# A change to a kernel

A Trainium2 kernel in Tile. Each change is traced through the code before it is run; then its result is given, and at the end why.

## The inputs

From the reference program:

~~~python
D_MODEL = 1024
BATCH = 1
SEQ = 1024
DEPTH = 4
N_MIXERS = 3
EPS = 1e-6
N_GLA = (DEPTH + 2) // 3
N_SGU = (DEPTH + 1) // 3
N_FOX = DEPTH // 3
GLA_HEADS = 4
GLA_DK = D_MODEL // (2 * GLA_HEADS)
GLA_DV = D_MODEL // GLA_HEADS
GLA_KD = GLA_HEADS * GLA_DK
GLA_VD = GLA_HEADS * GLA_DV
GLA_RANK = 16
GLA_NORMALIZER = 16.0
GLA_CHUNK = 64
GLA_IN = 2 * GLA_KD + 2 * GLA_VD + GLA_RANK
SGU_WIDTH = D_MODEL
SGU_GROUPS = 4
SGU_GDIM = SGU_WIDTH // SGU_GROUPS
SGU_CHUNK = 128
SGU_IN = 3 * SGU_WIDTH
FOX_HEADS = 16
FOX_DH = 64
FOX_AD = FOX_HEADS * FOX_DH
FOX_BLOCK = 128
FOX_IN = 4 * FOX_AD + FOX_HEADS
FORGET_BIAS_INIT = 2.0
kernel_name = "hybrid_gla_sgu_fox_trunk"
_drawn_inputs = setup_inputs
def setup_inputs(seed: int = 0) -> dict:
    key = jax.random.key(seed)
    ks = jax.random.split(key, 32)
    D = D_MODEL
    nrm = lambda k, shape, s: jax.random.normal(k, shape, jnp.float32) * s
    return {
        "x": nrm(ks[0], (BATCH, SEQ, D), 1.0),
        "c": nrm(ks[1], (BATCH, D), 1.0),
        "norm_pre_g": 1.0 + nrm(ks[2], (DEPTH, D), 0.1),
        "norm_post_g": 1.0 + nrm(ks[3], (DEPTH, D), 0.1),
        "w_mod": nrm(ks[4], (DEPTH, D, 3 * D), D ** -0.5),
        "b_mod": nrm(ks[5], (DEPTH, 3 * D), 0.01),
        "gla_w_in": nrm(ks[6], (N_GLA, D, GLA_IN), D ** -0.5),
        "gla_w_a2": nrm(ks[7], (N_GLA, GLA_RANK, GLA_KD), GLA_RANK ** -0.5),
        "gla_b_a": nrm(ks[8], (N_GLA, GLA_KD), 0.1),
        "gla_g_head": 1.0 + nrm(ks[9], (N_GLA, GLA_HEADS, GLA_DV), 0.1),
        "gla_w_out": nrm(ks[10], (N_GLA, GLA_VD, D), GLA_VD ** -0.5),
        "sgu_w_in": nrm(ks[11], (N_SGU, D, SGU_IN), D ** -0.5),
        "sgu_ln_g": 1.0 + nrm(ks[12], (N_SGU, SGU_WIDTH), 0.1),
        "sgu_ln_b": nrm(ks[13], (N_SGU, SGU_WIDTH), 0.1),
        "sgu_w_s": nrm(ks[14], (N_SGU, SGU_GROUPS, SGU_CHUNK, SGU_CHUNK), SGU_CHUNK ** -0.5),
        "sgu_b_s": 1.0 + nrm(ks[15], (N_SGU, SGU_GROUPS, SGU_CHUNK), 0.1),
        "sgu_w_out": nrm(ks[16], (N_SGU, SGU_WIDTH, D), SGU_WIDTH ** -0.5),
        "fox_w_in": nrm(ks[17], (N_FOX, D, FOX_IN), D ** -0.5),
        "fox_b_f": FORGET_BIAS_INIT + nrm(ks[18], (N_FOX, FOX_HEADS), 0.1),
        "fox_g_q": 1.0 + nrm(ks[19], (N_FOX, FOX_DH), 0.1),
        "fox_g_k": 1.0 + nrm(ks[20], (N_FOX, FOX_DH), 0.1),
        "fox_w_out": nrm(ks[21], (N_FOX, FOX_AD, D), FOX_AD ** -0.5),
    }
def setup_inputs(seed=0):
    import zlib
    import numpy as np
    out = dict(_drawn_inputs(seed))
    spreads = {}
    factors = {'fox_b_f': 25.896, 'fox_g_q': 2.889, 'fox_g_k': 2.991}
    for name, (base, spread) in spreads.items():
        noise = np.random.default_rng([zlib.crc32(name.encode()), seed]).standard_normal(out[name].shape)
        drawn = base * np.exp(spread * noise) if base else spread * noise
        out[name] = __import__('jax').numpy.asarray(drawn.astype(out[name].dtype))
    for name, factor in factors.items():
        out[name] = (out[name] * factor).astype(out[name].dtype)
    return out
~~~

## The kernel

This version passes the check below.

~~~python
from contextlib import ExitStack
import concourse.bass as bass
import concourse.tile as tile
from concourse import mybir
from concourse.masks import make_identity
from concourse._compat import with_exitstack
F32 = mybir.dt.float32
F32R = mybir.dt.float32r
U32 = mybir.dt.uint32
AF = mybir.ActivationFunctionType
ALU = mybir.AluOpType
AX = mybir.AxisListType
P = 128
SEQ = 1024
D = 1024
NT = SEQ // P
KT = D // P
EPS = 1e-6
BIG = 1.0e30
GLA_H, GLA_DK, GLA_DV = 4, 128, 256
LEVELS = (64, 32, 16, 8, 4, 2, 1)
FOX_H, FOX_DH = 16, 64
class Trunk:
    def __init__(self, ctx, tc, a, out, layers):
        self.tc, self.nc, self.a, self.out, self.layers = tc, tc.nc, a, out, layers
        PS = bass.MemoryType.PSUM
        pool = lambda name, bufs, **kw: ctx.enter_context(tc.tile_pool(name=name, bufs=bufs, **kw))
        self.cp = pool("const", 1)
        self.hp = pool("hp", 1)
        self.wp = pool("wp", 8)
        self.sp = pool("sp", 32)
        self.tp = pool("tp", 2)
        self.mp = pool("mp", 4)
        self.pj = pool("pj", 3, space=PS)
        self.pm = pool("pm", 3, space=PS)
        self.pb = pool("pb", 2, space=PS)
        self.dp = pool("dp", 1, space=bass.MemoryType.DRAM)
        self.n = 0
        self.bg = []
        self.wseq, self.wdone, self.wnext = [], [], 0
    def nm(self, s):
        self.n += 1
        return f"{s}_{self.n}"
    def s2(self, shape, dt=F32):
        return self.sp.tile([P] + shape, dt, tag="s2", name=self.nm("s2"))
    def s2f(self, shape, dt=F32):
        return self.sp.tile([P] + shape, dt, tag="s2", name=self.nm("s2"))
    def small(self, shape, dt=F32, tag="sm", bufs=None):
        return self.mp.tile([P] + shape, dt, tag=tag, name=self.nm(tag), bufs=bufs)
    def ps(self, tag="pj"):
        p = {"pj": self.pj, "pm": self.pm, "pb": self.pb}[tag]
        return p.tile([P, 512], F32, tag=tag, name=self.nm(tag))
    def setup(self):
        nc, cp, a = self.nc, self.cp, self.a
        self.ident = cp.tile([P, P], F32, name="ident")
        make_identity(nc, self.ident)
        self.ones = cp.tile([P, P], F32, name="ones")
        nc.vector.memset(self.ones, 1.0)
        self.half = cp.tile([P, 8], F32, name="neghalf")
        nc.vector.memset(self.half, -0.5)
        self.junk = cp.tile([P, 256], mybir.dt.bfloat16, name="junk")
        L = a["norm_pre_g"].shape[0]
        rows = cp.tile([P, P], F32, name="rows")
        nc.vector.memset(rows, 0.0)
        n = 0
        self.vcol = {}
        def put(key, ap, cnt):
            nonlocal n
            nc.sync.dma_start(out=rows[n:n + cnt, 0:ap.shape[1]], in_=ap)
            self.vcol[key] = n
            n += cnt
        put("c", a["c"].rearrange("b (k p) -> (b k) p", p=P), KT)
        put("gpre", a["norm_pre_g"].rearrange("l (k p) -> (l k) p", p=P), L * KT)
        put("ghead", a["gla_g_head"].rearrange("l h (k p) -> (l h k) p", p=P), 2 * 8)
        put("ba", a["gla_b_a"].rearrange("l (k p) -> (l k) p", p=P), 2 * 4)
        self.vcol["gq"] = n
        nc.sync.dma_start(out=rows[n:n + 1, 0:64], in_=a["fox_g_q"])
        nc.sync.dma_start(out=rows[n:n + 1, 64:128], in_=a["fox_g_q"])
        self.vcol["gk"] = n + 1
        nc.sync.dma_start(out=rows[n + 1:n + 2, 0:64], in_=a["fox_g_k"])
        nc.sync.dma_start(out=rows[n + 1:n + 2, 64:128], in_=a["fox_g_k"])
        n += 2
        put("bf", a["fox_b_f"], 1)
        pt = self.ps("pm")
        nc.tensor.transpose(pt[:, 0:P], rows, self.ident)
        self.vec = cp.tile([P, P], F32, name="vec")
        nc.vector.tensor_copy(self.vec, pt[:, 0:P])
        c0 = self.vcol["c"]
        th = cp.tile([P, KT], F32, name="cth")
        nc.scalar.activation(th, self.vec[:, c0:c0 + KT], AF.Tanh, scale=0.5)
        nc.vector.scalar_tensor_tensor(th, th, 1.0, self.vec[:, c0:c0 + KT], op0=ALU.add, op1=ALU.mult)
        self.cond = cp.tile([P, KT], F32, name="cond")
        nc.vector.tensor_scalar(self.cond, th, 0.5, None, op0=ALU.mult)
        g0 = self.vcol["ghead"]
        self.ghalf = cp.tile([P, 16], F32, name="ghalf")
        nc.vector.tensor_scalar(self.ghalf, self.vec[:, g0:g0 + 16], 0.5, None, op0=ALU.mult)
        self.lmask = cp.tile([P, len(LEVELS), 64], U32, name="lmask")
        mf = self.s2([len(LEVELS), 64])
        nc.vector.memset(mf, 1.0)
        for li, s in enumerate(LEVELS):
            nb = 64 // s
            v = mf[:, li, :].rearrange("p (b s) -> p b s", s=s)
            nc.gpsimd.affine_select(out=v, in_=v, pattern=[[-2 * s, nb], [0, s]], compare_op=ALU.is_ge,
                                    fill=0.0, base=0, channel_multiplier=1)
            nc.gpsimd.affine_select(out=v, in_=v, pattern=[[2 * s, nb], [0, s]], compare_op=ALU.is_ge,
                                    fill=0.0, base=s - 1, channel_multiplier=-1)
        nc.vector.tensor_copy(self.lmask, mf)
        self.hTh = self.hp.tile([P, KT, SEQ], F32R, name="hTh")
        self.hTl = self.hp.tile([P, KT, SEQ], F32R, name="hTl")
        self.xd = [self.dp.tile([SEQ, D], F32, name=f"xd{i}") for i in range(max(1, len(self.layers) - 1))]
        self.yd = [self.dp.tile([SEQ, D], F32, name=f"yd{i}") for i in range(len(self.layers))]
        self.G = [None] * 4
        self.SH = [None] * 4
        self.gg = [None] * 4
    def mod_pieces(self, l, cols, eng, wide=False):
        nc, a = self.nc, self.a
        if cols[0] < 4:
            self.G[l] = self.cp.tile([P, KT], F32, name=f"G{l}")
            self.SH[l] = self.cp.tile([P, KT], F32, name=f"SH{l}")
        else:
            self.gg[l] = self.cp.tile([P, D], F32, tag="gg", name=f"gg{l}", bufs=1)
        G, SH, gg = self.G[l], self.SH[l], self.gg[l]
        pieces = []
        def col(j):
            st = {}
            def begin():
                acc = self.sp.tile([P, 512], F32, tag="md", name=self.nm("md"), bufs=3)
                nc.gpsimd.memset(acc, 0.0)
                nc.sync.dma_start(out=acc[0:1, :], in_=a["b_mod"][l:l + 1, j * 512:(j + 1) * 512])
                st["acc"] = acc
            def step(kp):
                w = [self.s2([512]) if wide else self.sp.tile([P, 512], F32, tag="md", name=self.nm("md"), bufs=3)
                     for _ in range(2)]
                for i in range(2):
                    kt = 2 * kp + i
                    nc.sync.dma_start(out=w[i], in_=a["w_mod"][l, kt * P:(kt + 1) * P, j * 512:(j + 1) * 512])
                    e = eng[j % len(eng)]
                    e.scalar_tensor_tensor(st["acc"], w[i], self.cond[:, kt:kt + 1], st["acc"],
                                           op0=ALU.mult, op1=ALU.add)
            def finish():
                acc = st["acc"]
                if j < 4:
                    pt = self.ps("pm")
                    for i in range(4):
                        nc.tensor.matmul(pt[:, i:i + 1], acc[:, i * P:(i + 1) * P], self.ones[:, 0:1],
                                         start=True, stop=True)
                    k0 = (j % 2) * 4
                    if j < 2:
                        nc.vector.tensor_copy(SH[:, k0:k0 + 4], pt[:, 0:4])
                    else:
                        g0 = self.vcol["gpre"] + l * KT + k0
                        nc.vector.scalar_tensor_tensor(G[:, k0:k0 + 4], pt[:, 0:4], 1.0, self.vec[:, g0:g0 + 4],
                                                       op0=ALU.add, op1=ALU.mult)
                else:
                    cs = (j - 4) * 512
                    gp = self.s2([512])
                    nc.sync.dma_start(out=gp, in_=a["norm_post_g"][l:l + 1, cs:cs + 512].partition_broadcast(P))
                    pt = self.ps("pm")
                    nc.tensor.matmul(pt, self.ones, acc, start=True, stop=True)
                    nc.vector.tensor_tensor(gg[:, cs:cs + 512], pt, gp, op=ALU.mult)
            pieces.append(lambda: (begin(), step(0)))
            for kp in range(1, 4):
                pieces.append((lambda kp: lambda: (step(kp), finish() if kp == 3 else None))(kp))
        for j in cols:
            col(j)
        return pieces
    def background(self, n):
        for _ in range(min(n, len(self.bg))):
            self.bg.pop(0)()
    def load_w(self, srcs):
        nc = self.nc
        ncol = sum(s.shape[1] for s in srcs)
        parts = []
        for p4 in range(2):
            raw = self.wp.tile([P, 4, ncol], F32, tag="wraw", name=self.nm("wraw"), bufs=2)
            c = 0
            for s in srcs:
                w = s.shape[1]
                nc.sync.dma_start(out=raw[:, :, c:c + w],
                                  in_=s[p4 * 512:(p4 + 1) * 512, :].rearrange("(k p) n -> p k n", p=P))
                c += w
            hi = self.wp.tile([P, 4, ncol], F32R, tag="whl", name=self.nm("whi"))
            lo = self.wp.tile([P, 4, ncol], F32R, tag="whl", name=self.nm("wlo"))
            nc.scalar.copy(hi, raw)
            nc.gpsimd.tensor_tensor(lo, raw, hi.bitcast(F32), op=ALU.subtract)
            parts.append((hi, lo))
        return lambda kt: (parts[kt // 4][0][:, kt % 4, :], parts[kt // 4][1][:, kt % 4, :])
    def plan(self, srcs):
        self.wseq.append(srcs)
    def getw(self):
        while len(self.wdone) < min(self.wnext + 2, len(self.wseq)):
            self.wdone.append(self.load_w(self.wseq[len(self.wdone)]))
        w = self.wdone[self.wnext]
        self.wnext += 1
        return w
    def mm3(self, ps, lh, ll, rh, rl, first, last):
        nc = self.nc
        nc.tensor.matmul(ps, lh, rh, start=first, stop=False)
        nc.tensor.matmul(ps, lh, rl, start=False, stop=False)
        nc.tensor.matmul(ps, ll, rh, start=False, stop=last)
    def proj_tok(self, w, t, ncol, c0=0):
        ps = self.ps("pj")
        ts = slice(t * P, (t + 1) * P)
        for kt in range(KT):
            wh, wl = w(kt)
            self.mm3(ps[:, 0:ncol], self.hTh[:, kt, ts], self.hTl[:, kt, ts],
                     wh[:, c0:c0 + ncol], wl[:, c0:c0 + ncol], kt == 0, kt == KT - 1)
        return ps
    def proj_feat(self, w, c0, hf):
        ps = self.ps("pj")
        ts = slice(hf * 512, (hf + 1) * 512)
        for kt in range(KT):
            wh, wl = w(kt)
            self.mm3(ps, wh[:, c0:c0 + P], wl[:, c0:c0 + P], self.hTh[:, kt, ts], self.hTl[:, kt, ts],
                     kt == 0, kt == KT - 1)
        return ps
    def rsq(self, ss, n, scale, bias=EPS):
        nc = self.nc
        r = self.small([n], tag=f"r{n}")
        nc.gpsimd.tensor_scalar(r, ss, scale, bias, op0=ALU.mult, op1=ALU.add)
        nc.gpsimd.tensor_tensor(r, r, self.half[:, 0:1].to_broadcast([P, n]) if n > 8 else self.half[:, 0:n], op=ALU.pow)
        return r
    def entry_a(self, t, xt):
        nc = self.nc
        ss = self.small([1], tag="ss1")
        xn = self.tp.tile([P, D], F32, tag="x", name=self.nm("xn"), bufs=3)
        nc.scalar.activation(xn, xt, AF.Square, accum_out=ss)
        r = self.rsq(ss, 1, 1.0 / D)
        nc.vector.tensor_scalar(xn, xt, r, None, op0=ALU.mult)
        pts = []
        for k4 in range(2):
            pt = self.ps("pm")
            for i in range(4):
                kt = k4 * 4 + i
                nc.tensor.transpose(pt[:, i * P:(i + 1) * P], xn[:, kt * P:(kt + 1) * P], self.ident)
            pts.append(pt)
        return pts
    def entry_b(self, l, t, k4, src, h32):
        nc = self.nc
        G, SH = self.G[l], self.SH[l]
        ks, ts = slice(k4 * 4, (k4 + 1) * 4), slice(t * P, (t + 1) * P)
        for i in range(4):
            kt = k4 * 4 + i
            if i < 2:
                nc.vector.tensor_scalar(h32[:, i, :], src[:, i * P:(i + 1) * P], G[:, kt:kt + 1], SH[:, kt:kt + 1],
                                        op0=ALU.mult, op1=ALU.add)
            else:
                nc.scalar.activation(h32[:, i, :], src[:, i * P:(i + 1) * P], AF.Identity, scale=G[:, kt:kt + 1],
                                     bias=SH[:, kt:kt + 1])
        hi = self.hTh[:, ks, ts]
        nc.scalar.copy(hi, h32)
        e = nc.vector if k4 else nc.gpsimd
        e.tensor_tensor(self.hTl[:, ks, ts], h32, hi.bitcast(F32), op=ALU.subtract)
    def entry(self, l, t, xt):
        for k4, pt in enumerate(self.entry_a(t, xt)):
            self.entry_b(l, t, k4, pt, self.s2([4, P]))
    def plan_out(self, w_out):
        for _ in range(2):
            for cb in range(4):
                self.plan([w_out[:, cb * 256:(cb + 1) * 256]])
    def out_proj(self, li, l, x_src):
        nc = self.nc
        nxt = self.layers[li + 1] if li + 1 < len(self.layers) else None
        for hf in range(2):
            o = [[self.s2([512]) for _ in range(2)] for _ in range(4)]
            ss = [self.small([4], tag="so4", bufs=8) for _ in range(4)]
            for cb in range(4):
                w = self.getw()
                for t in range(4):
                    ps = self.proj_tok(w, hf * 4 + t, 256)
                    nc.vector.tensor_tensor(o[t][cb // 2][:, (cb % 2) * 256:(cb % 2) * 256 + 256], ps[:, 0:256],
                                            self.gg[l][:, cb * 256:(cb + 1) * 256], op=ALU.mult)
                    nc.scalar.activation(self.junk, ps[:, 0:256], AF.Square, accum_out=ss[t][:, cb:cb + 1])
                self.background(1)
            for t in range(4):
                tt = hf * 4 + t
                xt = self.tp.tile([P, D], F32, tag="x", name=self.nm("x"), bufs=3)
                nc.sync.dma_start(out=xt, in_=x_src[tt * P:(tt + 1) * P, :])
                s1 = self.small([1], tag="ss1")
                nc.vector.reduce_sum(s1, ss[t], axis=AX.X)
                r = self.rsq(s1, 1, 1.0 / D)
                for c in range(2):
                    cs = slice(c * 512, (c + 1) * 512)
                    nc.vector.scalar_tensor_tensor(xt[:, cs], o[t][c], r, xt[:, cs], op0=ALU.mult, op1=ALU.add)
                dst = self.out if nxt is None else self.xd[li]
                nc.sync.dma_start(out=dst[tt * P:(tt + 1) * P, :], in_=xt)
                if nxt is not None:
                    self.entry(nxt, tt, xt)
    def split_feat(self, li, kept):
        nc = self.nc
        for hf in range(2):
            ts = slice(hf * 512, (hf + 1) * 512)
            for kt in range(KT):
                if kt in kept:
                    y = kept[kt][hf]
                else:
                    y = self.s2([512])
                    nc.sync.dma_start(out=y, in_=self.yd[li][kt * P:(kt + 1) * P, ts])
                nc.scalar.copy(self.hTh[:, kt, ts], y)
                e = nc.vector if kt % 2 else nc.gpsimd
                e.tensor_tensor(self.hTl[:, kt, ts], y, self.hTh[:, kt, ts].bitcast(F32), op=ALU.subtract)
    def split_tok(self, li, kept, yscale):
        nc = self.nc
        for t in range(NT):
            ts = slice(t * P, (t + 1) * P)
            ya, yb = self.s2([512]), self.s2([256])
            nc.sync.dma_start(out=ya, in_=self.yd[li][ts, 0:512])
            nc.sync.dma_start(out=yb, in_=self.yd[li][ts, 512:768])
            for k4 in range(2):
                pt = self.ps("pm")
                for i in range(4):
                    kt = k4 * 4 + i
                    if kt < 4:
                        src = ya[:, kt * P:(kt + 1) * P]
                    elif kt < 6:
                        src = yb[:, (kt - 4) * P:(kt - 3) * P]
                    else:
                        src = kept[t // 2][:, t % 2, (kt - 6) * P:(kt - 5) * P]
                    nc.tensor.transpose(pt[:, i * P:(i + 1) * P], src, self.ident)
                ks = slice(k4 * 4, k4 * 4 + 4)
                y32 = self.s2([4, P])
                nc.vector.tensor_tensor(y32, pt.rearrange("p (k t) -> p k t", t=P),
                                        yscale[:, ks].unsqueeze(2).to_broadcast([P, 4, P]), op=ALU.mult)
                nc.scalar.copy(self.hTh[:, ks, ts], y32)
                nc.gpsimd.tensor_tensor(self.hTl[:, ks, ts], y32, self.hTh[:, ks, ts].bitcast(F32), op=ALU.subtract)
    def gla(self, li, l, x_src):
        nc, a = self.nc, self.a
        j = l // 3
        w_in, w_out = a["gla_w_in"][j], a["gla_w_out"][j]
        QO, KO, VO, ZO, AO = 0, 512, 1024, 2048, 3072
        wa2 = self.s2([512])[0:16]
        nc.sync.dma_start(out=wa2, in_=a["gla_w_a2"][j])
        alT = [self.s2([512])[0:16] for _ in range(2)]
        q, k, v, b, o, r = {}, {}, {}, {}, {}, {}
        def plan_v(h):
            self.plan([w_in[:, VO + h * 256:VO + (h + 1) * 256]] + ([w_in[:, AO:AO + 16]] if h == 0 else []))
        def plan_qk(h):
            self.plan([w_in[:, QO + h * P:QO + (h + 1) * P], w_in[:, KO + h * P:KO + (h + 1) * P]])
        def plan_z(h):
            self.plan([w_in[:, ZO + h * 256:ZO + (h + 1) * 256]])
        def do_v(h, w, hf):
            ncol = 272 if h == 0 else 256
            if h == 0:
                al = self.small([4, 16], tag="al")
            for t in range(hf * 4, hf * 4 + 4):
                ps = self.proj_tok(w, t, ncol)
                if t % 2 == 0:
                    v[h, t // 2] = self.s2([2, 256])
                nc.scalar.copy(v[h, t // 2][:, t % 2, :], ps[:, 0:256])
                if h == 0:
                    nc.vector.tensor_copy(al[:, t % 4, :], ps[:, 256:272])
            if h == 0:
                pt = self.ps("pm")
                for t in range(4):
                    nc.tensor.transpose(pt[0:16, t * P:(t + 1) * P], al[:, t, :], self.ident)
                nc.vector.tensor_copy(alT[hf], pt[0:16, :])
        def do_qk(h, w, hf):
            ps = self.proj_feat(w, 0, hf)
            q[h, hf] = self.s2([512])
            nc.scalar.activation(q[h, hf], ps, AF.Copy, scale=GLA_DK ** -0.5)
            ps = self.proj_feat(w, P, hf)
            k[h, hf] = self.s2([512])
            nc.vector.tensor_copy(k[h, hf], ps)
        def decay(h, hf):
            ba = self.vec[:, self.vcol["ba"] + j * 4 + h:self.vcol["ba"] + j * 4 + h + 1]
            ps = self.ps("pm")
            nc.tensor.matmul(ps, wa2[:, h * P:(h + 1) * P], alT[hf], start=True, stop=True)
            t1 = self.s2([512])
            nc.scalar.activation(t1, ps, AF.Abs, bias=ba)
            mn = self.s2([512])
            nc.vector.tensor_scalar(mn, ps, ba, 0.0, op0=ALU.add, op1=ALU.min)
            nc.scalar.activation(t1, t1, AF.Exp, scale=-1.0)
            nc.scalar.activation(t1, t1, AF.Ln, bias=1.0)
            nc.vector.tensor_tensor(mn, mn, t1, op=ALU.subtract)
            b[h, hf] = self.s2([512])
            for c in range(4):
                cs = slice(c * P, (c + 1) * P)
                nc.vector.tensor_tensor_scan(b[h, hf][:, cs], self.ones, mn[:, cs], 0.0, op0=ALU.mult, op1=ALU.add)
        IS = 1.0 / 16.0
        state = {}
        def mix(h, hf):
            qh, kh, bh = q[h, hf], k[h, hf], b[h, hf]
            b3 = bh.rearrange("p (c t) -> p c t", t=P)
            qe = self.s2([512])
            nc.scalar.activation(qe, bh, AF.Exp, scale=IS)
            ebl = self.small([4], tag="ebl")
            nc.vector.tensor_copy(ebl, qe.rearrange("p (c t) -> p c t", t=P)[:, :, P - 1])
            nc.gpsimd.tensor_tensor(qe, qe, qh, op=ALU.mult)
            qk = self.s2([512])
            nc.gpsimd.tensor_tensor(qk, qh, kh, op=ALU.mult)
            pa = self.ps("pm")
            for c in range(4):
                nc.tensor.matmul(pa[:, c:c + 1], qk[:, c * P:(c + 1) * P], self.ones[:, 0:1], start=True, stop=True)
            a0 = self.small([4], tag="a0")
            nc.vector.tensor_copy(a0, pa[:, 0:4])
            ke = self.s2([512])
            k3 = ke.rearrange("p (c t) -> p c t", t=P)
            nc.vector.tensor_tensor(k3, b3[:, :, P - 1:P].to_broadcast([P, 4, P]), b3, op=ALU.subtract)
            nc.scalar.activation(ke, ke, AF.Exp, scale=IS)
            nc.gpsimd.tensor_tensor(ke, ke, kh, op=ALU.mult)
            pt = self.ps("pm")
            for c in range(4):
                nc.tensor.transpose(pt[:, c * P:(c + 1) * P], ke[:, c * P:(c + 1) * P], self.ident)
            keT = self.s2([4, P])
            nc.scalar.copy(keT.rearrange("p c d -> p (c d)"), pt)
            ets = []
            for s in LEVELS:
                et = self.s2([512])
                view = lambda ap: ap.rearrange("p (n s) -> p n s", s=2 * s)
                ev, bv, qv, kv = view(et), view(bh), view(qh), view(kh)
                nb = 512 // (2 * s)
                ref = bv[:, :, s - 1:s].to_broadcast([P, nb, s])
                nc.vector.tensor_tensor(ev[:, :, s:], bv[:, :, s:], ref, op=ALU.subtract)
                if s > 1:
                    nc.vector.tensor_tensor(ev[:, :, 0:s], ref, bv[:, :, 0:s], op=ALU.subtract)
                    nc.scalar.activation(et, et, AF.Exp, scale=IS)
                    nc.gpsimd.tensor_tensor(ev[:, :, 0:s], ev[:, :, 0:s], kv[:, :, 0:s], op=ALU.mult)
                else:
                    nc.scalar.activation(ev[:, :, 1:2], ev[:, :, 1:2], AF.Exp, scale=IS)
                nc.vector.tensor_tensor(ev[:, :, s:], ev[:, :, s:], qv[:, :, s:], op=ALU.mult)
                ets.append(et)
            for cp in range(2):
                at = self.tp.tile([P, 2, P], F32, tag="at", name=self.nm("at"), bufs=2)
                for i in range(2):
                    lp = self.ps("pb")
                    c0 = (cp * 2 + i) * P
                    for n, s in enumerate(LEVELS):
                        et = ets[n]
                        lhs = et if s > 1 else kh
                        nc.tensor.matmul(lp[:, n * 64:(n + 1) * 64], lhs[:, c0:c0 + P],
                                         et[:, c0:c0 + P].rearrange("p (n s) -> p n s", s=2 * s)[:, :, s:],
                                         start=True, stop=True)
                    nc.vector.tensor_scalar(at[:, i, :], self.ident, a0[:, cp * 2 + i:cp * 2 + i + 1], None, op0=ALU.mult)
                    for n, s in enumerate(LEVELS):
                        nc.vector.copy_predicated(
                            at[:, i, :].rearrange("p (n s) -> p n s", s=2 * s)[:, :, s:],
                            self.lmask[:, n, :].rearrange("p (n s) -> p n s", s=s),
                            lp[:, n * 64:(n + 1) * 64].rearrange("p (n s) -> p n s", s=s))
                oo = v[h, hf * 2 + cp]
                o[h, hf * 2 + cp] = oo
                if cp == 0:
                    ss = self.small([4], tag="ss4")
                for i in range(2):
                    c = cp * 2 + i
                    cg = hf * 4 + c
                    vt = v[h, cg // 2][:, cg % 2, :]
                    po = self.ps("pm")
                    if cg > 0:
                        nc.tensor.matmul(po[:, 0:256], qe[:, c * P:(c + 1) * P], state[h], start=True, stop=False)
                    nc.tensor.matmul(po[:, 0:256], at[:, i, :], vt, start=cg == 0, stop=True)
                    if cg < NT - 1:
                        pu = self.ps("pm")
                        nc.tensor.matmul(pu[:, 0:256], keT[:, c, :], vt, start=True, stop=True)
                        sn = self.tp.tile([P, 256], F32, tag="st", name=self.nm("st"), bufs=2)
                        if cg == 0:
                            nc.vector.tensor_copy(sn, pu[:, 0:256])
                        else:
                            nc.vector.scalar_tensor_tensor(sn, state[h], ebl[:, c:c + 1], pu[:, 0:256],
                                                           op0=ALU.mult, op1=ALU.add)
                        state[h] = sn
                    nc.scalar.copy(oo[:, i, :], po[:, 0:256])
                    nc.scalar.activation(self.junk[:, 0:256], oo[:, i, :], AF.Square, accum_out=ss[:, c:c + 1])
            r[h, hf] = self.rsq(ss, 4, 1.0 / GLA_DV)
        def gate(h):
            w = self.getw()
            for t in range(NT):
                ps = self.proj_tok(w, t, 256)
                if t % 2 == 0:
                    th = self.s2([2, 256])
                self.silu2(th[:, t % 2, :], ps[:, 0:256])
                oo = o[h, t // 2][:, t % 2, :]
                nc.vector.scalar_tensor_tensor(oo, oo, r[h, t // 4][:, t % 4:t % 4 + 1], th[:, t % 2, :],
                                               op0=ALU.mult, op1=ALU.mult)
                if t % 2 == 1 and h < GLA_H - 1:
                    nc.sync.dma_start(
                        out=self.yd[li][(t - 1) * P:(t + 1) * P, h * 256:(h + 1) * 256].rearrange("(i p) n -> p i n", p=P),
                        in_=o[h, t // 2])
            self.background(2)
        plan_v(0)
        plan_qk(0)
        for h in range(GLA_H):
            if h + 1 < GLA_H:
                plan_v(h + 1)
                plan_qk(h + 1)
            if h < 2:
                plan_z(h)
        plan_z(2)
        plan_z(3)
        self.plan_out(w_out)
        wv, wq = self.getw(), self.getw()
        for hf in range(2):
            do_v(0, wv, hf)
            do_qk(0, wq, hf)
            decay(0, hf)
        for h in range(GLA_H):
            n = h + 1
            if n < GLA_H:
                w = self.getw()
                for hf in range(2):
                    do_v(n, w, hf)
                self.background(2)
            mix(h, 0)
            if n < GLA_H:
                w = self.getw()
                for hf in range(2):
                    do_qk(n, w, hf)
                    decay(n, hf)
                self.background(2)
            mix(h, 1)
            if h < 2:
                gate(h)
        gate(2)
        gate(3)
        g0 = j * 8
        self.split_tok(li, [o[3, i] for i in range(4)], self.ghalf[:, g0:g0 + 8])
        self.out_proj(li, l, x_src)
    def sgu(self, li, l, x_src):
        nc, a = self.nc, self.a
        j = l // 3
        w_in, w_out = a["sgu_w_in"][j], a["sgu_w_out"][j]
        wm = self.s2([4, P])
        nc.sync.dma_start(out=wm, in_=a["sgu_w_s"][j].rearrange("g t s -> t g s"))
        nc.gpsimd.affine_select(out=wm, in_=wm, pattern=[[0, 4], [-1, P]], compare_op=ALU.is_ge, fill=0.0, base=0,
                                channel_multiplier=1)
        wsT = self.s2([4, P])
        pt = self.ps("pm")
        for g in range(4):
            nc.tensor.transpose(pt[:, g * P:(g + 1) * P], wm[:, g, :], self.ident)
        nc.scalar.copy(wsT.rearrange("p g t -> p (g t)"), pt)
        lg, lb = [self.s2([512]) for _ in range(2)], [self.s2([512]) for _ in range(2)]
        for c in range(2):
            cs = slice(c * 512, (c + 1) * 512)
            nc.sync.dma_start(out=lg[c], in_=a["sgu_ln_g"][j:j + 1, cs].partition_broadcast(P))
            nc.sync.dma_start(out=lb[c], in_=a["sgu_ln_b"][j:j + 1, cs].partition_broadcast(P))
        v = [[self.s2([512]) for _ in range(2)] for _ in range(NT)]
        st = [self.small([2, 6], tag="bn", bufs=NT) for _ in range(NT)]
        def do_v(g, w, t):
            ps = self.proj_tok(w, t, 256)
            nc.scalar.activation(v[t][g // 2][:, (g % 2) * 256:(g % 2) * 256 + 256], ps[:, 0:256], AF.Gelu_apprx_tanh)
            if g % 2 == 1:
                nc.vector.bn_stats(st[t][:, g // 2, :], v[t][g // 2])
        def norm(t):
            mv = self.small([2], tag="mv")
            nc.vector.bn_aggr(mv, st[t])
            r = self.rsq(mv[:, 1:2], 1, 1.0)
            for c in range(2):
                nc.vector.tensor_scalar(v[t][c], v[t][c], mv[:, 0:1], r, op0=ALU.subtract, op1=ALU.mult)
                nc.gpsimd.tensor_tensor(v[t][c], v[t][c], lg[c], op=ALU.mult)
                nc.gpsimd.tensor_tensor(v[t][c], v[t][c], lb[c], op=ALU.add)
        bsb = self.s2([4, 1, P])
        nc.sync.dma_start(out=bsb.rearrange("p g o t -> p (g o t)"),
                          in_=a["sgu_b_s"][j:j + 1].rearrange("o g t -> o (g t)").partition_broadcast(P))
        blk = lambda c0: self.plan([w_in[:, c0:c0 + 256]])
        for g in range(4):
            blk(D + g * 256)
        for g in range(4):
            blk(g * 256)
            blk(2 * D + g * 256)
        self.plan_out(w_out)
        w0, w1 = self.getw(), self.getw()
        for hf in range(2):
            for g, w in ((0, w0), (1, w1)):
                for t in range(hf * 4, hf * 4 + 4):
                    do_v(g, w, t)
        for g in (2, 3):
            w = self.getw()
            for t in range(NT):
                do_v(g, w, t)
                if g == 3:
                    norm(t)
            self.background(2)
        for g in range(4):
            y = {}
            w = self.getw()
            for fb in range(2):
                y[fb] = [self.s2([512]) for _ in range(2)]
                for hf in range(2):
                    ps = self.proj_feat(w, fb * P, hf)
                    nc.scalar.activation(y[fb][hf], ps, AF.Gelu_apprx_tanh)
            self.background(2)
            for fb in range(2):
                c0 = (g % 2) * 256 + fb * P
                for hf in range(2):
                    pm = self.ps("pb")
                    for n in range(4):
                        nc.tensor.matmul(pm[:, n * P:(n + 1) * P], v[hf * 4 + n][g // 2][:, c0:c0 + P], wsT[:, g, :],
                                         start=True, stop=True)
                    mx = self.s2([4, P])
                    nc.vector.tensor_tensor(mx, pm.rearrange("p (n t) -> p n t", t=P),
                                            bsb[:, g].to_broadcast([P, 4, P]), op=ALU.add)
                    yt = y[fb][hf]
                    nc.gpsimd.tensor_tensor(yt, yt, mx.rearrange("p n t -> p (n t)"), op=ALU.mult)
            self.zgate(li, self.getw(), g, y, g == 3)
            self.background(2)
        self.split_feat(li, {6: y[0], 7: y[1]})
        self.out_proj(li, l, x_src)
    def zgate(self, li, w, g, y, keep):
        nc = self.nc
        for fb in range(2):
            for hf in range(2):
                ps = self.proj_feat(w, fb * P, hf)
                th = self.s2([512])
                self.silu2(th, ps)
                yt = y[fb][hf]
                nc.vector.scalar_tensor_tensor(yt, yt, 0.5, th, op0=ALU.mult, op1=ALU.mult)
                if not keep:
                    f0 = g * 256 + fb * P
                    nc.sync.dma_start(out=self.yd[li][f0:f0 + P, hf * 512:(hf + 1) * 512], in_=yt)
    def fox(self, li, l, x_src):
        nc, a = self.nc, self.a
        j = l // 3
        w_in, w_out = a["fox_w_in"][j], a["fox_w_out"][j]
        AD = FOX_H * FOX_DH
        nfd = self.dp.tile([FOX_H, SEQ], F32, name=f"nf{l}")
        nfT = [self.s2([512])[0:FOX_H] for _ in range(2)]
        mneg = self.cp.tile([P, P], F32, name=f"mneg{l}")
        nc.gpsimd.memset(mneg, 0.0)
        nc.gpsimd.affine_select(out=mneg, in_=mneg, pattern=[[-1, P]], compare_op=ALU.is_ge, fill=-BIG,
                                base=0, channel_multiplier=1)
        gq = self.small([1], tag="gq", bufs=1)
        nc.vector.tensor_scalar(gq, self.vec[:, self.vcol["gq"]:self.vcol["gq"] + 1], FOX_DH ** -0.5, None, op0=ALU.mult)
        gk = self.vec[:, self.vcol["gk"]:self.vcol["gk"] + 1]
        bf = self.vec[0:FOX_H, self.vcol["bf"]:self.vcol["bf"] + 1]
        def forget(hf, al):
            pt = self.ps("pm")
            for t in range(4):
                nc.tensor.transpose(pt[0:FOX_H, t * P:(t + 1) * P], al[:, t, :], self.ident)
            f = pt[0:FOX_H, :]
            t1, mn = self.s2([512])[0:FOX_H], self.s2([512])[0:FOX_H]
            nc.scalar.activation(t1, f, AF.Abs, bias=bf)
            nc.vector.tensor_scalar(mn, f, bf, 0.0, op0=ALU.add, op1=ALU.min)
            nc.scalar.activation(t1, t1, AF.Exp, scale=-1.0)
            nc.scalar.activation(t1, t1, AF.Ln, bias=1.0)
            nc.vector.tensor_tensor(t1, t1, mn, op=ALU.subtract)
            for c in range(4):
                c0 = c * P
                init = nfT[hf][:, c0 - 1:c0] if c else (nfT[0][:, 511:512] if hf else 0.0)
                nc.vector.tensor_tensor_scan(nfT[hf][:, c0:c0 + P], self.ones[0:FOX_H], t1[:, c0:c0 + P], init,
                                             op0=ALU.mult, op1=ALU.add)
            nc.sync.dma_start(out=nfd[:, hf * 512:(hf + 1) * 512], in_=nfT[hf])
        def raw(w, hf, ncol=256, al=None):
            r = []
            for t in range(hf * 4, hf * 4 + 4):
                ps = self.proj_tok(w, t, ncol)
                if t % 2 == 0:
                    r.append(self.s2([2, 256]))
                nc.scalar.copy(r[-1][:, t % 2, :], ps[:, 0:256])
                if al is not None:
                    nc.vector.tensor_copy(al[:, t % 4, :], ps[:, 256:272])
            return r
        def do_v(g, w, hf):
            al = self.small([4, 16], tag="al") if g == 0 else None
            r = raw(w, hf, 272 if g == 0 else 256, al)
            if g == 0:
                forget(hf, al)
            return r
        def do_qk(w, hf):
            r = raw(w, hf)
            ss = self.small([4, 4], tag="ssq")
            for i in range(2):
                sq = self.s2([2, 256])
                nc.gpsimd.tensor_tensor(sq, r[i], r[i], op=ALU.mult)
                nc.vector.reduce_sum(ss[:, 2 * i:2 * i + 2, :], sq.rearrange("p i (h d) -> p i h d", d=FOX_DH), axis=AX.X)
            rs = self.rsq(ss.rearrange("p t h -> p (t h)"), 16, 1.0 / FOX_DH).rearrange("p (t h) -> p t h", h=4)
            for i in range(2):
                rv = r[i].rearrange("p i (h d) -> p i h d", d=FOX_DH)
                nc.vector.tensor_tensor(rv, rv, rs[:, 2 * i:2 * i + 2, :].unsqueeze(3).to_broadcast([P, 2, 4, FOX_DH]),
                                        op=ALU.mult)
            return r
        own, oth = (slice(0, 64), slice(64, P)), (slice(64, P), slice(0, 64))
        def flip(src, c0, hf, scale):
            pt = self.ps("pm")
            for t in range(4):
                nc.tensor.transpose(pt[:, t * P:(t + 1) * P], src[hf * 2 + t // 2][:, t % 2, c0:c0 + P], self.ident)
            hi = [self.s2([512], F32R) for _ in range(2)]
            for i in range(2):
                nc.scalar.activation(hi[i][own[i]], pt[own[i]], AF.Copy, scale=scale[own[i]])
            return pt, hi
        def flip_q(src, hf):
            pt, hi = flip(src, 0, hf, gq)
            lo = self.s2([512], F32R)
            for i in range(2):
                nc.vector.scalar_tensor_tensor(lo[own[i]], pt[own[i]], gq[own[i]], hi[i][own[i]].bitcast(F32),
                                               op0=ALU.mult, op1=ALU.subtract)
                nc.vector.tensor_copy(hi[i][oth[i]], hi[i][own[i]].bitcast(F32))
            return hi + [lo]
        def flip_k(src, hf):
            pt, hi = flip(src, P, hf, gk)
            for i in range(2):
                nc.vector.scalar_tensor_tensor(hi[i][oth[i]], pt[own[i]], gk[own[i]], hi[i][own[i]].bitcast(F32),
                                               op0=ALU.mult, op1=ALU.subtract)
            return hi
        def attn(pr, qk, v, y):
            ks, nf = [], []
            vc = (pr % 2) * P
            for hb in range(2):
                nh = []
                for c in range(2):
                    n1 = self.s2([512])
                    nc.sync.dma_start(out=n1, in_=nfd[2 * pr + hb:2 * pr + hb + 1, c * 512:(c + 1) * 512].partition_broadcast(P))
                    nh.append(n1)
                nf.append(nh)
            for ib in range(NT):
                if ib % 4 == 0:
                    ks.append(flip_k(qk, ib // 4))
                    qs = flip_q(qk, ib // 4)
                n = ib * P
                qc = slice((ib % 4) * P, (ib % 4 + 1) * P)
                pts = []
                for hb in range(2):
                    p = self.tp.tile([P, D], F32, tag="x", name=self.nm("p"), bufs=3)
                    m = self.small([3], tag="mx")
                    db = self.small([P], tag="db")
                    nc.gpsimd.tensor_tensor(db, nf[hb][ib // 4][:, qc], mneg, op=ALU.add)
                    nm = 0
                    for c in range((n + P + 511) // 512):
                        w = min(512, n + P - c * 512)
                        sp = self.ps("pb")
                        nc.tensor.matmul(sp[:, 0:w], qs[hb][:, qc], ks[c][hb][:, 0:w], start=True, stop=False)
                        nc.tensor.matmul(sp[:, 0:w], qs[2][own[hb], qc], ks[c][hb][own[hb], 0:w], start=False, stop=True)
                        d0 = w if c * 512 + w < n + P else w - P
                        if d0 > 0:
                            nc.vector.tensor_tensor_reduce(p[:, c * 512:c * 512 + d0], sp[:, 0:d0], nf[hb][c][:, 0:d0],
                                                           op0=ALU.add, op1=ALU.max, scale=1.0, scalar=-3.0e38,
                                                           accum_out=m[:, nm:nm + 1])
                            nm += 1
                        if d0 < w:
                            nc.vector.tensor_tensor_reduce(p[:, n:n + P], sp[:, d0:w], db, op0=ALU.add, op1=ALU.max,
                                                           scale=1.0, scalar=-3.0e38, accum_out=m[:, nm:nm + 1])
                            nm += 1
                    ng = self.small([1], tag="ng")
                    nc.vector.tensor_reduce(ng, m[:, 0:nm], axis=AX.X, op=ALU.max, negate=True)
                    ls = self.small([2], tag="ls")
                    nc.scalar.activation(p[:, 0:n + P], p[:, 0:n + P], AF.Exp, bias=ng, accum_out=ls[:, 0:1])
                    nc.vector.reciprocal(ls[:, 1:2], ls[:, 0:1])
                    nc.gpsimd.tensor_scalar(p[:, 0:n + P], p[:, 0:n + P], ls[:, 1:2], 0.0, op0=ALU.mult, op1=ALU.add)
                    ph = []
                    for c in range((n + P + 511) // 512):
                        nb = min(4, ib + 1 - c * 4)
                        pt = self.ps("pm")
                        for b in range(nb):
                            nc.tensor.transpose(pt[:, b * P:(b + 1) * P], p[:, (c * 4 + b) * P:(c * 4 + b + 1) * P], self.ident)
                        ptt = self.s2([512])
                        if c == 0 or hb == 0:
                            nc.scalar.copy(ptt[:, 0:nb * P], pt[:, 0:nb * P])
                        else:
                            nc.vector.tensor_copy(ptt[:, 0:nb * P], pt[:, 0:nb * P])
                        ph.append(ptt)
                    pts.append(ph)
                po = self.ps("pm")
                for jb in range(ib + 1):
                    for hb in range(2):
                        nc.tensor.matmul(po[own[hb], 0:P], v[jb // 2][:, jb % 2, vc + hb * 64:vc + hb * 64 + 64],
                                         pts[hb][jb // 4][:, (jb % 4) * P:(jb % 4 + 1) * P], start=jb == 0, stop=jb == ib)
                nc.vector.tensor_copy(y[ib // 4][:, qc], po[:, 0:P])
        def plan_v(g):
            self.plan([w_in[:, 2 * AD + g * 256:2 * AD + (g + 1) * 256]] + ([w_in[:, 4 * AD:4 * AD + 16]] if g == 0 else []))
        def plan_qk(p):
            self.plan([w_in[:, p * P:(p + 1) * P], w_in[:, AD + p * P:AD + (p + 1) * P]])
        def plan_z(g):
            self.plan([w_in[:, 3 * AD + g * 256:3 * AD + (g + 1) * 256]])
        NP = FOX_H // 2
        plan_v(0)
        plan_qk(0)
        for p in range(NP):
            if p + 1 < NP:
                if p % 2:
                    plan_v((p + 1) // 2)
                plan_qk(p + 1)
            if p % 2:
                plan_z(p // 2)
        self.plan_out(w_out)
        wv, wq = self.getw(), self.getw()
        v, qk = [], []
        for hf in range(2):
            v += do_v(0, wv, hf)
            qk += do_qk(wq, hf)
        for p in range(NP):
            if p % 2 == 0:
                y = {0: [self.s2([512]) for _ in range(2)], 1: [self.s2([512]) for _ in range(2)]}
            if p + 1 < NP:
                if p % 2:
                    w = self.getw()
                    v2 = do_v((p + 1) // 2, w, 0) + do_v((p + 1) // 2, w, 1)
                w = self.getw()
                qk2 = do_qk(w, 0) + do_qk(w, 1)
                self.background(3)
            attn(p, qk, v, y[p % 2])
            if p % 2:
                self.zgate(li, self.getw(), p // 2, y, p == NP - 1)
                v = v2
            qk = qk2
        self.split_feat(li, {6: y[0], 7: y[1]})
        self.out_proj(li, l, x_src)
    def silu2(self, dst, ps):
        nc = self.nc
        nc.scalar.activation(dst, ps, AF.Tanh, scale=0.5)
        nc.vector.scalar_tensor_tensor(dst, dst, 1.0, ps, op0=ALU.add, op1=ALU.mult)
    def run(self):
        nc = self.nc
        self.setup()
        x = self.a["x"][0]
        l0 = self.layers[0]
        xts, raw = {}, []
        def load_x(t):
            xts[t] = self.tp.tile([P, D], F32, tag="x", name=self.nm("x"), bufs=3)
            nc.sync.dma_start(out=xts[t], in_=x[t * P:(t + 1) * P, :])
        def first(t):
            row = []
            for pt in self.entry_a(t, xts[t]):
                r = self.s2([4, P])
                nc.scalar.copy(r.rearrange("p k t -> p (k t)"), pt)
                row.append(r)
            raw.append(row)
        load_x(0)
        pcs = self.mod_pieces(l0, (0, 2, 1, 3), [nc.vector], True)
        for t in range(NT):
            first(t)
            if t + 1 < NT:
                load_x(t + 1)
            for _ in range(4):
                if pcs:
                    pcs.pop(0)()
        for t in range(NT):
            for k4 in range(2):
                r = raw[t][k4]
                self.entry_b(l0, t, k4, r.rearrange("p k t -> p (k t)"), r)
        src = x
        for li, l in enumerate(self.layers):
            self.bg += self.mod_pieces(l, range(4, 6), [nc.vector])
            if li + 1 < len(self.layers):
                self.bg += self.mod_pieces(self.layers[li + 1], range(4), [nc.vector])
            getattr(self, ("gla", "sgu", "fox")[l % 3])(li, l, src)
            if li < len(self.xd):
                src = self.xd[li]
@with_exitstack
def trunk(ctx, tc, a, out, layers=(0, 1, 2, 3)):
    Trunk(ctx, tc, a, out, layers).run()
_INS = ["x", "c", "norm_pre_g", "norm_post_g", "w_mod", "b_mod", "gla_w_in", "gla_w_a2", "gla_b_a", "gla_g_head",
        "gla_w_out", "sgu_w_in", "sgu_ln_g", "sgu_ln_b", "sgu_w_s", "sgu_b_s", "sgu_w_out", "fox_w_in", "fox_b_f",
        "fox_g_q", "fox_g_k", "fox_w_out"]
def kernel(**inputs):
    import numpy as _np
    import concourse.bacc as _bacc
    from concourse.bass_utils import run_bass_kernel_spmd as _run
    nc = _bacc.Bacc("TRN2", target_bir_lowering=False, num_devices=1)
    arrays, a = {}, {}
    for name in _INS:
        v = _np.ascontiguousarray(inputs[name])
        arrays[f"in_{name}"] = v
        a[name] = nc.dram_tensor(f"in_{name}", v.shape, mybir.dt.from_np(v.dtype), kind="ExternalInput").ap()
    out = nc.dram_tensor("out_0", (1, SEQ, D), F32, kind="ExternalOutput").ap()
    with tile.TileContext(nc, schedule_with_timeline_sim=True) as tc:
        trunk(tc, a, out[0])
    r = _run(nc, [arrays], core_ids=[0])
    return r.results[0]["out_0"]
~~~

## The check

Each version is built for the chip and then run in the instruction-level simulator with its race detector on. The run must end, and the outputs must be finite and agree with the reference within bounds. A version can fail by a data race, a semaphore race, a deadlock, NaN or inf, wrong values, a read of memory that it has not written, or a refusal by the build. The simulator fills memory that was never written with NaN and refuses most reads of bytes that still belong to an earlier tile. Tile gives a tile its slot at its first write; tiles of one tag take their slots in the order in which the code first writes them, while other ready work may be reordered; a deadlock over slots is found when the kernel is built.

## Change 1, to the kernel above

~~~diff
--- before.py
+++ after.py
@@ -812,16 +812,14 @@
                 nc.scalar.copy(r.rearrange("p k t -> p (k t)"), pt)
                 row.append(r)
             raw.append(row)
-        load_x(0)
-        pcs = self.mod_pieces(l0, (0, 2, 1, 3), [nc.vector], True)
+        for t in range(3):
+            load_x(t)
+        for pc in self.mod_pieces(l0, (0, 2, 1, 3), [nc.vector], True):
+            pc()
         for t in range(NT):
+            if t >= 3:
+                load_x(t)
             first(t)
-            if t + 1 < NT:
-                load_x(t + 1)
-            for _ in range(4):
-                if pcs:
-                    pcs.pop(0)()
-        for t in range(NT):
             for k4 in range(2):
                 r = raw[t][k4]
                 self.entry_b(l0, t, k4, r.rearrange("p k t -> p (k t)"), r)
~~~

### Trace

1. The diff, piece by piece.
   - `load_x(0)` becomes `for t in range(3): load_x(t)`. It touches tag `"x"` of `self.tp` (`bufs=3`, each tile `[P, D]` F32) and the sync DMA queue.
   - `pcs = self.mod_pieces(...)` with interleaved pops becomes a loop that runs every piece before any `first`. It touches tags `"s2"` (32 slots), `"md"` (3), `"pm"` (3 banks), and `G`, `SH`.
   - Inside the t loop, `load_x(t)` for t >= 3 now stands before `first(t)`. The prefetch `load_x(t + 1)` after `first(t)` is gone.
   - The second t loop is merged, so `entry_b` for tile t follows `first(t)` directly. It touches `raw[t]`, `hTh`, `hTl`.

2. Pieces of the modulation. `mod_pieces` appends four lambdas per column j: `begin(), step(0)`, then step 1, step 2, and step 3 with `finish`. With cols (0, 2, 1, 3) there are 16 pieces. The old loop popped 4 for each t and was empty after t = 3; the new loop runs the same 16 in the same order. The `G`/`SH` tiles are created in the call because `cols[0] < 4`, before any piece runs. Column j = 0 fills `SH[:, 0:4]`, j = 2 `G[:, 0:4]`, j = 1 `SH[:, 4:8]`, j = 3 `G[:, 4:8]`. Does the merged `entry_b` read a column not yet written? No: all 16 pieces precede t = 0 in the code, and Tile's dependency tracking makes the reads of `G[:, kt:kt + 1]` wait for the writes.

3. Slots of `"md"` and `"s2"` during the pieces. With `wide=True` the weight tiles come from `self.s2([512])`, two per step, 32 in all; each is dead after one `scalar_tensor_tensor`. Only `acc` takes tag `"md"`, one per column, so four tiles go through three slots, and each is dead after its `finish` matmuls. `mf` from `setup` is dead after the copy to `lmask`. Can `"s2"` fill? The later `raw` tiles take two per t, 16 in all, and in the new order each is dead after its own `entry_b`. Old order: 16 raws lived together with the weight tiles. The new order lowers the pressure, so this closes.

4. Banks of `"pm"`. `finish` takes one `pm` tile and copies it out. `entry_a` takes two and `first` copies each to `r` by `nc.scalar.copy`. Each is freed by an instruction that needs no other `pm` tile, so three banks suffice.

5. The merged `entry_b`. It receives `src = r.rearrange("p k t -> p (k t)")` and `h32 = r`, so `h32[:, i, :]` is written in place over `src[:, i * P:(i + 1) * P]`, same bytes, same extent. `hi = self.hTh[:, ks, ts]` and `self.hTl[:, ks, ts]` for t use their own 128 columns. `raw[t]` is appended at the end of `first(t)`, so `raw[t][k4]` exists when the merged loop indexes it. No index is out of range, and t runs 0 to 7 with each `load_x` called once (0, 1, 2, then 3 to 7). This part holds.

6. Tag `"x"`: who writes it first, and in what order? `load_x` has `xts[t] = self.tp.tile([P, D], F32, tag="x", ..., bufs=3)`, first written by its `dma_start`. `entry_a` has `xn = self.tp.tile([P, D], F32, tag="x", name=self.nm("xn"), bufs=3)`, first written by `nc.scalar.activation(xn, xt, AF.Square, accum_out=ss)`. Both use the same pool, same tag, same three slots.
   Old order of first writes: x0, xn0, x1, xn1, x2, xn2, and so on. Slots: x0 in A, xn0 in B, x1 in C. Then xn1 needs a slot: x0 is last read by `nc.vector.tensor_scalar(xn, xt, r, ...)` of t = 0, which needs only x0, xn0 and `r`, all available, so A frees. The next, x2, takes B once the eight transposes of xn0 are done. No wait closes on itself.

7. New order of first writes: x0, x1, x2, xn0, xn1, x3 would follow only in its turn. In full: x0, x1, x2, xn0 (t = 0), xn1 (t = 1), xn2 (t = 2), x3, xn3, and so on. The first three DMAs take all three slots A, B, C. The fourth first write is the Square of t = 0, into xn0. Which slot can it have?
   - A holds x0. Its readers are the Square of t = 0, which is itself the instruction waiting for a slot, and the `tensor_scalar` of t = 0, which writes xn0 and needs `r`, which comes from `ss`, written by that same Square.
   - B holds x1. Its readers are the Square and `tensor_scalar` of t = 1, writing xn1. xn1 is a later tile of the same tag, first written after xn0.
   - C holds x2, with readers at t = 2 that write xn2, later still.
   So every slot's release waits on an instruction that itself waits for a slot of this tag.

8. Can anything break the ring? Could other work free a slot: `mod_pieces` touches none of tag `"x"`, and `out_proj`, which also uses it, comes later in first-write order. Could x1 or x2 be deferred so that xn0 goes first? Tiles of one tag are first written in the order of the code, so x1 and x2 come before xn0, and their DMAs have no dependency that would hold them back. Could x0 be released early? Release depends on all accessors, and two accessors of x0 come after xn0's slot is given. Could xn0 share x0's bytes? It is a separate `tile()`, not an in-place write. Is the count really 3? Both sites pass `bufs=3`, overriding the pool's 2. With a fourth slot xn0 would fit; with three it does not.

9. Remaining places. The prefetch for t >= 3 is merely later in the code; had t = 0 gone through, x3 would wait for an old tile, which is ordinary. Arithmetic is unchanged, since `entry_b` sees the same operands. DMA legality and shapes are as before: `[P, D]` from `x[t * P:(t + 1) * P, :]`. No new operand touches PSUM or a new engine. No race or wrong value is reached.

10. Weighing. The rest of the reordering is sound: modulation first and `entry_b` merged both keep their data dependencies. The triple preload, however, fills tag `"x"` with x0, x1, x2, while each of these can be consumed only by an instruction that needs an xn tile of the same tag. This holds on every schedule, because the order within a tag is fixed, and it is met at the first token tile, when the build assigns slots. The forecast is a deadlock over slots found at build time.

Verdict before the run: it deadlocks (chance of passing: 2 in 100).

### Result

The version deadlocked.

~~~text
DeadlockException: Deadlock detected!
Tile xn_47_284 (needed by I-285, InstActivation from kernel.py::227) is waiting for a slot of tag 'x' of pool 'tp' (bufs=3); all of that tag's slots are held by x_3_143, x_4_145, x_5_147.
Tile wraw_160_974 (needed by I-975, InstDMACopy from kernel.py::179) is waiting for a slot of tag 'wraw' of pool 'wp' (bufs=2); all of that tag's slots are held by wraw_122_592, wraw_125_598.
Tile whi_123_594 (needed by I-596, InstTensorCopy from kernel.py::184) is waiting for a slot of tag 'whl' of pool 'wp' (bufs=8); all of that tag's slots are held by whi_111_567, whi_114_574, whi_117_581, whi_120_588, wlo_112_568, wlo_115_575, wlo_118_582, wlo_121_589.
Tile md_384_2540 (needed by I-2542, InstDMACopy from kernel.py::136) is waiting for a slot of tag 'md' of pool 'sp' (bufs=3); all of that tag's slots are held by md_178_1200, md_297_1961, md_383_2537.
If the tiles on a line above must be live at the same time, raise bufs= for their tag or give some of them another tag.
  line 851, in kernel: with tile.TileContext(nc, schedule_with_timeline_sim=True) as tc:
~~~

## Trying a fix

Step 7 found this fault: `xn_47_284`, first written by the Square (I-285), finds all three slots of tag `x` held by preloads `x_3_143`, `x_4_145` and `x_5_147`. One slot must stay free for the normalised tile, so two preloads fit; a fourth slot would cost 4 KiB per partition.

~~~diff
--- before.py
+++ after.py
@@ -813,10 +813,10 @@
                 row.append(r)
             raw.append(row)
-        for t in range(3):
+        for t in range(2):
             load_x(t)
         for pc in self.mod_pieces(l0, (0, 2, 1, 3), [nc.vector], True):
             pc()
         for t in range(NT):
-            if t >= 3:
+            if t >= 2:
                 load_x(t)
             first(t)
~~~

First writes become x0, x1, xn0, xn1, x2, xn2, x3. xn0 takes the free slot, xn1 takes x0's after the `tensor_scalar` of t = 0, and every later tile takes one whose readers need no new `x` slot. Each tile is loaded once and no space is added. The `wraw`, `whl` and `md` waits are likely consequences of the blocked entry; an independent fault among them is the remaining risk, and a small one. Chance of passing: 94 in 100.

The patched version passed the check.

The run confirms that two preloads leave `xn0` its slot, and the `wraw`, `whl` and `md` waits did not return; it tests no third preload with more slots, and the patched version was not run on a chip. The patch cures the fault for the check. It gives up one upfront load: `x2` now follows `first(1)` in the code, as it did before change 1, so of the deeper preload only the early load of `x1` is kept. Modulation first and the merged `entry_b` stay.

## Why change 1 failed

The deciding rule comes from the check's text and Tile's slot rules: tiles of one tag are first written in code order, and a slot frees only after all accessors of its tile. Before the change, `load_x(t + 1)` stood after `first(t)`, so each `xn` came before the next x tile, and at its first write the only x tile it had to share the tag with was the one it reads.

On a chip. The build stops while the instructions are being ordered, so no program exists and nothing reaches a chip.

The trace in hindsight. Steps 7 and 8 decided it, and the result bears out that reordering did not rescue the version. The first-write orders in steps 6 and 7 recount correctly, as do step 3's four `acc` tiles, 16 raws and 32 weight tiles. One clause of step 3 is false: "16 raws lived together with the weight tiles". The old loop ran out of pieces at t = 3, so only 8 of the 16 raws stand before the last weight tiles in the code. The conclusion drawn from it, that `"s2"` does not fill, is not affected, and the patched version, which keeps the new order of pieces and raws, passed.

To carry over. When a change deepens a prefetch, list the tag's first writes in code order and check that the tile its consumer writes under the same tag finds a slot that is free, or one whose current tile can be released by work that needs no further slot of the tag.
